# A change to a kernel

A Trainium2 kernel in Tile. Each change is traced through the code before it is run; then its result is given, and at the end why.

## The reference

~~~python
import math
import jax, jax.numpy as jnp
from jax import lax
import numpy as np
D_MODEL = 1024
BATCH = 1
SEQ = 512
DEPTH = 1
HEAD_DIM = 64
SWA_HEADS = 8
SWA_KV_HEADS = 2
SWA_GROUP = SWA_HEADS // SWA_KV_HEADS
WINDOW = 128
DIFF_HEADS = 4
DIFF_VDIM = 2 * HEAD_DIM
BLOCK = 128
D_FF = 2816
CONV_WIDTH = 3
RMS_EPS = 1e-6
NEG_INF = -1e30
SWA_Q = SWA_HEADS * HEAD_DIM
SWA_KV = SWA_KV_HEADS * HEAD_DIM
DIFF_QK = DIFF_HEADS * 2 * HEAD_DIM
DIFF_V = DIFF_HEADS * DIFF_VDIM
IN_COLS = SWA_Q + 2 * SWA_KV + 2 * DIFF_QK + DIFF_V + 2 * D_MODEL
kernel_name = "hybrid_swa_sink_diffattn_alibi_convffn_adaln"
def _rmsnorm(x, g):
    xf = x.astype(jnp.float32)
    y = xf * lax.rsqrt(jnp.mean(xf * xf, axis=-1, keepdims=True) + RMS_EPS)
    return (y * g.astype(jnp.float32)).astype(x.dtype)
def _alibi_slopes(n):
    return jnp.array([2.0 ** (-8.0 * (i + 1) / n) for i in range(n)], dtype=jnp.float32)
def _sliding_window_attention(q, k, v, sinks, slopes):
    b, s, _, d = q.shape
    nb = s // BLOCK
    qb = q.reshape(b, nb, BLOCK, SWA_KV_HEADS, SWA_GROUP, d)
    def with_prev(t):
        tb = t.reshape(b, nb, BLOCK, SWA_KV_HEADS, d)
        prev = jnp.concatenate([jnp.zeros_like(tb[:, :1]), tb[:, :-1]], axis=1)
        return jnp.concatenate([prev, tb], axis=2)
    kb, vb = with_prev(k), with_prev(v)
    scores = jnp.einsum('bnqkgd,bnskd->bnkgqs', qb, kb).astype(jnp.float32) * (d ** -0.5)
    qi = jnp.arange(BLOCK)[:, None]
    kj = jnp.arange(2 * BLOCK)[None, :]
    delta = qi + BLOCK - kj
    key_pos = jnp.arange(nb)[:, None, None] * BLOCK - BLOCK + kj[None]
    valid = (delta >= 0) & (delta < WINDOW) & (key_pos >= 0)
    bias = -slopes[:, :, None, None] * delta.astype(jnp.float32)
    scores = jnp.where(valid[None, :, None, None], scores + bias, NEG_INF)
    sink = jnp.broadcast_to(sinks.astype(jnp.float32).reshape(SWA_KV_HEADS, SWA_GROUP, 1, 1),
                            scores.shape[:-1] + (1,))
    probs = jax.nn.softmax(jnp.concatenate([scores, sink], axis=-1), axis=-1)[..., :-1]
    out = jnp.einsum('bnkgqs,bnskd->bnqkgd', probs.astype(v.dtype), vb)
    return out.reshape(b, s, SWA_HEADS * d)
def _diff_attention(q, k, v, lam, lam_init, subln_g, slopes):
    b, s = q.shape[:2]
    nb = s // BLOCK
    qb = jnp.moveaxis(q.reshape(b, nb, BLOCK, DIFF_HEADS, 2, HEAD_DIM), 1, 0)
    key_pos = jnp.arange(s)
    scale = HEAD_DIM ** -0.5
    def block_fn(args):
        qblk, n = args
        scores = jnp.einsum('bqhmd,bshmd->bhmqs', qblk, k).astype(jnp.float32) * scale
        q_pos = n * BLOCK + jnp.arange(BLOCK)
        delta = q_pos[:, None] - key_pos[None, :]
        scores = scores - slopes[:, None, None, None] * delta.astype(jnp.float32)
        scores = jnp.where(delta >= 0, scores, NEG_INF)
        p = jax.nn.softmax(scores, axis=-1)
        a = p[:, :, 0] - lam * p[:, :, 1]
        return jnp.einsum('bhqs,bshe->bqhe', a.astype(v.dtype), v)
    out = lax.map(block_fn, (qb, jnp.arange(nb)))
    out = jnp.moveaxis(out, 0, 1).reshape(b, s, DIFF_HEADS, DIFF_VDIM)
    out = _rmsnorm(out, subln_g) * (1.0 - lam_init)
    return out.reshape(b, s, DIFF_V)
def _conv_ffn(h, w_up, conv_w, conv_b, w_down):
    u = h @ w_up
    a, g = jnp.split(u, 2, axis=-1)
    s = a.shape[1]
    ap = jnp.pad(a, ((0, 0), (CONV_WIDTH - 1, 0), (0, 0)))
    a = ap[:, 0:s] * conv_w[0] + ap[:, 1:s + 1] * conv_w[1] + ap[:, 2:s + 2] * conv_w[2] + conv_b
    return (jax.nn.gelu(a, approximate=False) * g) @ w_down
def setup_inputs(seed: int = 0) -> dict:
    key = jax.random.key(seed)
    ks = jax.random.split(key, 20)
    nrm = lambda k, shape, s: jax.random.normal(k, shape, jnp.float32) * s
    D = D_MODEL
    return {
        "x": nrm(ks[0], (BATCH, SEQ, D), 1.0),
        "c": nrm(ks[1], (BATCH, D), 1.0),
        "w_ada": nrm(ks[2], (DEPTH, D, 6 * D), 0.5 * D ** -0.5),
        "b_ada": nrm(ks[3], (DEPTH, 6 * D), 0.02),
        "norm1_g": 1.0 + nrm(ks[4], (DEPTH, D), 0.02),
        "w_in": nrm(ks[5], (DEPTH, D, IN_COLS), D ** -0.5),
        "swa_sinks": nrm(ks[6], (DEPTH, SWA_HEADS), 1.0),
        "diff_lambda": nrm(ks[7], (DEPTH, 4, HEAD_DIM), 0.1),
        "diff_subln_g": 1.0 + nrm(ks[8], (DEPTH, DIFF_VDIM), 0.02),
        "w_branch_swa": nrm(ks[9], (DEPTH, SWA_Q, D), SWA_Q ** -0.5),
        "w_branch_diff": nrm(ks[10], (DEPTH, DIFF_V, D), DIFF_V ** -0.5),
        "w_out": nrm(ks[11], (DEPTH, D, D), D ** -0.5),
        "norm2_g": 1.0 + nrm(ks[12], (DEPTH, D), 0.02),
        "w_up": nrm(ks[13], (DEPTH, D, 2 * D_FF), D ** -0.5),
        "conv_w": nrm(ks[14], (DEPTH, CONV_WIDTH, D_FF), CONV_WIDTH ** -0.5),
        "conv_b": nrm(ks[15], (DEPTH, D_FF), 0.02),
        "w_down": nrm(ks[16], (DEPTH, D_FF, D), D_FF ** -0.5),
        "final_g": 1.0 + nrm(ks[17], (D,), 0.02),
    }
def reference(x, c, w_ada, b_ada, norm1_g, w_in, swa_sinks, diff_lambda, diff_subln_g,
              w_branch_swa, w_branch_diff, w_out, norm2_g, w_up, conv_w, conv_b, w_down, final_g):
    b, s, _ = x.shape
    sizes = [SWA_Q, SWA_KV, SWA_KV, DIFF_QK, DIFF_QK, DIFF_V, D_MODEL, D_MODEL]
    points = [int(p) for p in np.cumsum(sizes)[:-1]]
    slopes_swa = _alibi_slopes(SWA_HEADS).reshape(SWA_KV_HEADS, SWA_GROUP)
    slopes_diff = _alibi_slopes(DIFF_HEADS)
    cs = jax.nn.silu(c)
    for l in range(DEPTH):
        mod = cs @ w_ada[l] + b_ada[l]
        shift1, scale1, gate1, shift2, scale2, gate2 = [m[:, None, :] for m in jnp.split(mod, 6, axis=-1)]
        h = _rmsnorm(x, norm1_g[l]) * (1.0 + scale1) + shift1
        proj = h @ w_in[l]
        qa, ka, va, qd, kd, vd, ga, gd = jnp.split(proj, points, axis=-1)
        out_a = _sliding_window_attention(
            qa.reshape(b, s, SWA_HEADS, HEAD_DIM),
            ka.reshape(b, s, SWA_KV_HEADS, HEAD_DIM),
            va.reshape(b, s, SWA_KV_HEADS, HEAD_DIM),
            swa_sinks[l], slopes_swa)
        lam_init = 0.8 - 0.6 * math.exp(-0.3 * l)
        lp = diff_lambda[l].astype(jnp.float32)
        lam = jnp.exp(jnp.sum(lp[0] * lp[1])) - jnp.exp(jnp.sum(lp[2] * lp[3])) + lam_init
        out_d = _diff_attention(
            qd.reshape(b, s, DIFF_HEADS, 2, HEAD_DIM),
            kd.reshape(b, s, DIFF_HEADS, 2, HEAD_DIM),
            vd.reshape(b, s, DIFF_HEADS, DIFF_VDIM),
            lam, lam_init, diff_subln_g[l], slopes_diff)
        merged = (jax.nn.sigmoid(ga) * (out_a @ w_branch_swa[l])
                  + jax.nn.sigmoid(gd) * (out_d @ w_branch_diff[l]))
        x = x + gate1 * (merged @ w_out[l])
        h2 = _rmsnorm(x, norm2_g[l]) * (1.0 + scale2) + shift2
        x = x + gate2 * _conv_ffn(h2, w_up[l], conv_w[l], conv_b[l], w_down[l])
    return _rmsnorm(x, final_g)
_drawn_inputs = setup_inputs
def setup_inputs(seed=0):
    import zlib
    import numpy as np
    out = dict(_drawn_inputs(seed))
    spreads = {}
    factors = {'norm1_g': 8.0,
     'swa_sinks': 100.505,
     'diff_lambda': 3.973,
     'diff_subln_g': 27.309,
     'norm2_g': 8.0,
     'conv_b': 22.233,
     'final_g': 24.826}
    for name, (base, spread) in spreads.items():
        noise = np.random.default_rng([zlib.crc32(name.encode()), seed]).standard_normal(out[name].shape)
        drawn = base * np.exp(spread * noise) if base else spread * noise
        out[name] = __import__('jax').numpy.asarray(drawn.astype(out[name].dtype))
    for name, factor in factors.items():
        out[name] = (out[name] * factor).astype(out[name].dtype)
    return out
~~~

## The kernel

This version passes the check below. Parts that the changes do not touch are left out, as marked.

~~~python
from contextlib import ExitStack
import concourse.bass as bass
import concourse.tile as tile
from concourse import mybir
from concourse.masks import make_identity
from concourse._compat import with_exitstack
F32 = mybir.dt.float32
F32R = mybir.dt.float32r
AF = mybir.ActivationFunctionType
ALU = mybir.AluOpType
PSUM = bass.MemoryType.PSUM
P = 128
D = 1024
S = 512
KT = D // P
NT = S // P
DFF = 2816
FT = DFF // P
EPS = 1e-6
NEG = -1e30
LAM_INIT = 0.2
SWA_PAIRS = 4
DIFF_HEADS = 4
WB = 3
HP = 100000
ST = 6
ADA_LAG = 1
ADA_EVERY = 8
ADA_EASY = 20
ROW_BEHIND = {0: -3, 4: -2}
ADA_START = 4
V_LAG = 13
STAT_LAG = 10
NORM_LAG = 16
SWA_FILL = (2, 2, 5, 2, 2, 2, 2, 3)
DIFF_FILL = (3, 2, 4, 2)
WARM_FIRST = 3
WARM_EARLY = 5
WARM = 8
COL_KA = 512
COL_VA = 640
COL_QD = 768
COL_KD = 1280
COL_VD = 1792
COL_GA = 2304
COL_GD = 3328
@with_exitstack
def kernel_body(
    ctx: ExitStack,
    tc: tile.TileContext,
    x: bass.AP,
    c: bass.AP,
    w_ada: bass.AP,
    b_ada: bass.AP,
    norm1_g: bass.AP,
    w_in: bass.AP,
    swa_sinks: bass.AP,
    diff_lambda: bass.AP,
    diff_subln_g: bass.AP,
    w_branch_swa: bass.AP,
    w_branch_diff: bass.AP,
    w_out: bass.AP,
    norm2_g: bass.AP,
    w_up: bass.AP,
    conv_w: bass.AP,
    conv_b: bass.AP,
    w_down: bass.AP,
    final_g: bass.AP,
    out: bass.AP,
):
    nc = tc.nc
    xd, wada, win, wout, wup, wdown = x[0], w_ada[0], w_in[0], w_out[0], w_up[0], w_down[0]
    wba, wbd, od = w_branch_swa[0], w_branch_diff[0], out[0]
    def pool(name, bufs=1, space=None, stack=ctx):
        kw = {} if space is None else {"space": space}
        return stack.enter_context(tc.tile_pool(name=name, bufs=bufs, reuse_waits="tile", **kw))
    cpool = pool("const")
    big = pool("big")
    wp = pool("w")
    ps = pool("ps", space=PSUM)
    def bank(tag, bufs, shape, name, dt=F32):
        return ps.tile(shape, dt, tag=tag, bufs=bufs, name=name)
    def fbank(name):
        return bank("f", 2, [P, S], name)
    def sbank(name, shape=(P, S)):
        return bank("s", 3, list(shape), name)
    def tbank(name, shape=(P, S)):
        return bank("t", 2, list(shape), name)
    def vbank(name):
        return bank("v", 1, [P, S], name)
    def raw_tile(shape, name):
        return wp.tile(shape, F32, tag="raw", bufs=4, name=name)
    splits = []
    def split_pair(raw, shape, name):
        hi = wp.tile(shape, F32R, tag="whi", bufs=WB, name=name + "_h")
        lo = wp.tile(shape, F32R, tag="wlo", bufs=WB, name=name + "_l")
        splits.append(split(hi, lo, raw))
        return hi, lo
    def split(hi, lo, src):
        cast = nc.scalar.copy(hi, src)
        return cast, nc.vector.tensor_sub(lo, src, hi.bitcast(F32))
    def mm3(o, lh, ll, rh, rl, start, stop):
        nc.tensor.matmul(o, lh, rh, start=start, stop=False)
        nc.tensor.matmul(o, lh, rl, start=False, stop=False)
        nc.tensor.matmul(o, ll, rh, start=False, stop=stop)
    def mm3_rows(groups):
        for a, b, start, stop in ((0, 0, True, False), (0, 1, False, False), (1, 0, False, True)):
            for o, lhs, rhs in groups:
                nc.tensor.matmul(o, lhs[a], rhs[b], start=start, stop=stop)
    ones = cpool.tile([P, P], F32, name="ones")
    nc.gpsimd.memset(ones, 1.0)
    ident = cpool.tile([P, P], F32, name="ident")
    make_identity(nc, ident)
    warm = cpool.tile([P, 1], F32, name="warm")
# ... lines 115 to 140 left out
    acc6 = {i: (fbank, sbank, vbank)[(0, 0, 1, 2, 1, 1)[i]](f"a{i}") for i in DONE}
    ones4 = ones.unsqueeze(1).to_broadcast([P, 4, P])
    def keep_warm(n):
        while n:
# ... lines 145 to 208 left out
    pc8 = tbank("pc8", (P, 8))
# ... lines 210 to 216 left out
    pc = tbank("pc", (P, NR))
# ... lines 218 to 225 left out
    ac, mods, wts = {}, {}, {}
    def ac_first(gi, b):
        a = pp.tile([P, 2, P], F32, tag=f"ac{b}", bufs=2, name=f"ac{gi}_{b}")
# ... lines 229 to 233 left out
        ac.setdefault(gi, {})[b] = a
    def ac_ops(gi, low):
# ... lines 236 to 239 left out
        for n, kk in enumerate(order):
            if gi == 1 and n == 2:
                low()
            a = ac[gi][kk % 2]
            nc.vector.scalar_tensor_tensor(a, aw[:, :, kk], cs[:, kk : kk + 1], a, ALU.mult, ALU.add)
        nc.vector.tensor_add(ac[gi][0], ac[gi][0], ac[gi][1])
# ... lines 246 to 256 left out
    def early_mod(gi):
        pa = tbank(f"pa{gi}", (P, 2, P))
        direct(pa, 0, gi, (6, 7))
        return pa
    def reduce_mod(gi, early=None):
        pa = early or tbank(f"pa{gi}", (P, 2, P))
        for j in range(2):
            if early:
                if j:
                    direct(pa, 1, gi, (6, 7))
                nc.tensor.matmul(pa[:, j], ac[gi][0][:, j], ones, start=False, stop=True)
            else:
                nc.tensor.matmul(pa[:, j, 0:1], ac[gi][0][:, j], ones[:, 0:1], start=True, stop=True)
        return pa
    def finish_mod(k, pa):
        m = pp.tile([P, 16], F32, tag="mod", bufs=3, name=f"mod{k}")
        last = nc.vector.scalar_tensor_tensor(
# ... lines 274 to 280 left out
        return last
# ... lines 282 to 307 left out
    def h_turn(k):
        pts[k] = tbank(f"xt{k}")
# ... lines 310 to 312 left out
        hf = pp.tile([P, S], F32, tag="hf", bufs=2, name=f"hf{k}")
# ... lines 314 to 320 left out
    def mm_k(k, part):
        wh, wl = wts[k]
        last = k == KT - 1
        if part == (2 if last else 1):
            return
        for i in DONE:
            for p in (1, 2) if last and part else (0, 1) if part == 0 and not last else (part,):
                lhs, rhs = ((wh, hTh), (wl, hTh), (wh, hTl))[p]
                nc.tensor.matmul(
                    acc6[i], lhs[:, i * P : (i + 1) * P], rhs[k], start=k == 0 and p == 0, stop=last and p == 2
# ... lines 331 to 343 left out
    pts[0] = tbank("xt0")
# ... lines 345 to 348 left out
    pa0 = tbank("pa0", (P, 2, P))
# ... lines 350 to 401 left out
            if gi and gi + 2 < KT:
                ac_first(gi + 2, 1)
                ac_first(gi + 2, 0)
            if gi:
                h_turn(gi + 1)
            last_mod = finish_mod(gi + 1, pa)
            if gi:
                split_lo(gi + 1, 0)
                split_lo(gi + 1, 1)
            h_tile(gi + 1)
        mm_k(gi, 2)
    man.close()
    p1.close()
    at = ExitStack()
    ap = pool("att", stack=at)
    qa = big.tile([P, 4, 2, S], F32R, tag="qa", name="qa")
    ka = big.tile([P, 2, S], F32R, tag="kvA", name="ka")
    va = big.tile([P, 4, P], F32, tag="kvB", name="va")
    outa = [big.tile([P, 4, S], F32R, tag=f"out{g}", name=f"outa{g}") for g in "hl"]
    def evac(hi, lo, src, scale=None):
        if scale is None:
            nc.scalar.copy(hi, src)
            nc.vector.tensor_sub(lo, src, hi.bitcast(F32))
        else:
            nc.scalar.activation(hi, src, AF.Copy, scale=scale)
            return nc.vector.scalar_tensor_tensor(lo, src, scale, hi.bitcast(F32), ALU.mult, ALU.subtract)
    def evac_q(i):
        return evac(qa[:, i, 0], qa[:, i, 1], acc6[i], qsc[:, i : i + 1])
    evac_q(0)
    evac(ka[:, 0], ka[:, 1], acc6[4])
    evac_q(2)
    vT = ap.tile([P, S], F32, tag="tmp", bufs=2, name="vaT")
    nc.scalar.copy(vT, acc6[5])
    read_q1 = evac_q(1)
    def turn_va():
        pv = tbank("pva")
        for t in range(NT):
            nc.tensor.transpose(pv[:, t * P : (t + 1) * P], vT[:, t * P : (t + 1) * P], ident)
        nc.scalar.copy(va, pv.rearrange("p (t d) -> p t d", t=NT))
    pcv = tbank("pcv", (P, 88))
    nc.tensor.transpose(pcv, crow, ident[:88, :88])
    cv = cpool.tile([P, P], F32, name="cv")
    nc.vector.tensor_copy(cv[:, :88], pcv)
    def load_cols(src, col, name):
        r = raw_tile([P, KT, P], name)
        nc.sync.dma_start(r, src[:, col : col + P].rearrange("(a p) n -> p a n", p=P))
        return split_pair(r, [P, KT, P], name)
    def proj(o, wts, rh, rl, sl=slice(0, S)):
        wh, wl = wts
        for k in range(KT):
            mm3(o[:, sl], wh[:, k], wl[:, k], rh[:, k, sl], rl[:, k, sl], k == 0, k == KT - 1)
    man = ExitStack()
    man.enter_context(tc.manual_schedule(engines={nc.tensor.engine}))
    units, loaded, later = [], [], []
    current, tick = [], [0]
    def prefetch():
        while units and len(loaded) < 2:
            load, run = units.pop(0)
            loaded.append((load(), run))
    def fill(n):
        for _ in range(n):
            if not current:
                prefetch()
                if loaded:
                    wts, run = loaded.pop(0)
                    current.append(run(wts))
                    if tick[0]:
                        prefetch()
            if tick[0] == 7:
                prefetch()
            if current:
                try:
                    next(current[0])
                except StopIteration:
                    current.clear()
            for e in list(later):
                e[0] -= 1
                if e[0] <= 0:
                    later.remove(e)
                    e[1]()
# ... lines 482 to 489 stand in the diff
            mm3(o, wh[:, k, cl], wl[:, k, cl], rhs[0][k0 + k], rhs[1][k0 + k], k == 0, k == nk - 1)
            if k < nk - 1:
                yield
    hT = (hTh, hTl)
    class Pair:
        pass
    def swa_scores(i, blocks):
        if 0 in blocks:
            c = pairs[i] = Pair()
            c.mx, c.nm, c.lsum, c.es = (
                ap.tile([P, 2, NT], F32, tag=t, bufs=2, name=f"{t}{i}") for t in ("mx", "nm", "lsum", "es")
            )
            c.sb = [ap.tile([P, 2, P], F32, tag="st0", bufs=2, name=f"st{i}_0")]
            c.sb += [ap.tile([P, 2, 256], F32, tag="st", bufs=ST, name=f"st{i}_{n}") for n in range(1, NT)]
            c.pT = []
        c = pairs[i]
        sps = {
            (g, j): vbank(f"sw{i}_{g}_{j}").rearrange("p (a q) -> p a q", a=2)
            if len(blocks) == NT and (g, j) == (1, 1) else sbank(f"sw{i}_{g}_{j}", (P, 2, 256))
            for g in sorted({n // 2 for n in blocks}) for j in range(2)
        }
        for n in blocks:
            w = P if n == 0 else 2 * P
            k0 = max(0, n - 1) * P
            qs, ks = slice(n * P, (n + 1) * P), slice(k0, k0 + w)
            mm3_rows([
                (
                    sps[n // 2, j][:, n % 2, :w],
                    [qa[64 * j : 64 * j + 64, i, b, qs] for b in range(2)],
                    [ka[64 * j : 64 * j + 64, b, ks] for b in range(2)],
                )
                for j in range(2)
# ... lines 522 to 527 stand in the diff
                        c.sb[n][:, j, :w], sps[n // 2, j][:, n % 2, :w], dsw[:, 256 - w : 256], 1.0, -3e38, ALU.add, ALU.max,
                        c.mx[:, j, n : n + 1],
                    )
    def swa_softmax(i):
        with tc.high_priority(offset=HP):
            c = pairs[i]
            for j in range(2):
                h = i + 4 * j
                slope = 2.0 ** -(h + 1)
                nc.vector.tensor_scalar(c.nm[:, j], c.mx[:, j], -slope, nsink[:, h : h + 1], ALU.mult, ALU.min)
                nc.scalar.activation(c.es[:, j], c.nm[:, j], AF.Exp, bias=sink[:, h : h + 1])
                for n in range(NT):
                    w = P if n == 0 else 2 * P
                    nc.scalar.activation(
                        c.sb[n][:, j, :w], c.sb[n][:, j, :w], AF.Exp, bias=c.nm[:, j, n : n + 1], scale=slope,
                        accum_out=c.lsum[:, j, n : n + 1],
                    )
                nc.vector.tensor_add(c.lsum[:, j], c.lsum[:, j], c.es[:, j])
                nc.vector.reciprocal(c.lsum[:, j], c.lsum[:, j])
                for n in range(NT):
# ... lines 548 to 557 stand in the diff
                kb, n = 2 * b + m // 2, 2 * b + m // 2 + m % 2
                off = (kb - max(0, n - 1)) * P
# ... lines 560 to 568 stand in the diff
                rows = slice(64 * j, 64 * j + 64)
                nc.tensor.matmul(
                    o[rows, kb * P : kb * P + w], va[:, kb, rows],
                    pairs[i].pT[j][:, kb * 256 : kb * 256 + w],
                    start=kb == 0, stop=kb == 3, tile_position=(0, 64 * j),
                )
        with tc.high_priority(offset=HP), tc.issue_after(pairs[3].divided.ins) if i == 2 else ExitStack():
            evac(outa[0][:, i], outa[1][:, i], o)
    heads = {}
    def add_head(h):
        def q(wts):
            t = heads[h] = ap.tile([P, 6, S], F32R, tag="qkv", bufs=2, name=f"qkv{h}")
            o = fbank(f"pq{h}")
            yield from steps(o, wts, hT, KT)
            evac(t[:, 0], t[:, 1], o, 2.0 ** (2 * h - 1))
        def k(wts):
            t = heads[h]
            o = fbank(f"pk{h}")
            yield from steps(o, wts, hT, KT)
            evac(t[:, 2], t[:, 3], o)
        def v(wts):
            t = heads[h]
            o = fbank(f"pw{h}")
            yield from steps(o, wts, hT, KT)
            vT = ap.tile([P, S], F32, tag="tmp", bufs=2, name=f"vT{h}")
            with tc.high_priority(offset=HP):
                nc.scalar.copy(vT, o)
            def turn():
                pv = tbank(f"pv{h}")
                for m in range(NT):
                    nc.tensor.transpose(pv[:, m * P : (m + 1) * P], vT[:, m * P : (m + 1) * P], ident)
                evac(t[:, 4], t[:, 5], pv)
            after(V_LAG, turn)
        for run, col in ((q, COL_QD), (k, COL_KD), (v, COL_VD)):
            units.append((lambda col=col: load_cols(win, col + h * P, f"w{col}_{h}"), run))
    AW = 384
    def diff_scores(*ss):
        ops = []
        for s in ss:
            h, n = divmod(s, NT)
            t = heads[h]
            w = (n + 1) * P
            if n == 0:
                firsts[h] = [sbank(f"sd{h}_{m}", (P, 2, 256)) for m in range(2)]
            sps = [
                firsts[h][m][:, n, :w] if n < 2 else (vbank if n + m == 4 else sbank)(f"sd{h}_{n}_{m}")[:, :w]
                for m in range(2)
            ]
            mm3_rows([
                (
                    sps[m],
                    [t[64 * m : 64 * m + 64, b, n * P : (n + 1) * P] for b in range(2)],
                    [t[64 * m : 64 * m + 64, 2 + b, :w] for b in range(2)],
                )
                for m in range(2)
            ])
            ops.append((s, sps, w))
        for s, sps, w in ops:
            h, n = divmod(s, NT)
            mx = ap.tile([P, 2], F32, tag="dmx", bufs=3, name=f"dmx{h}_{n}")
            pm = []
            for m in range(2):
                st = ap.tile([P, w], F32, tag="st", bufs=ST, name=f"sd{h}_{n}_{m}")
                with tc.high_priority(offset=HP):
                    nc.vector.tensor_tensor_reduce(
                        st, sps[m], ddf[:, 512 - w : 512], 1.0, -3e38, ALU.add, ALU.max, mx[:, m : m + 1]
                    )
                pm.append(st)
            scored[s] = mx, pm
    def diff_softmax(*ss):
        with tc.high_priority(offset=HP):
            for s in ss:
                nc.vector.tensor_scalar_mul(scored[s][0], scored[s][0], -(2.0 ** (-2 * (s // NT + 1))))
            behind = ExitStack()
            for s in ss:
                h, n = divmod(s, NT)
                slope = 2.0 ** (-2 * (h + 1))
                mx, pm = scored[s]
                lsum = ap.tile([P, 2], F32, tag="dls", bufs=3, name=f"dls{h}_{n}")
                for m in range(2):
                    exp = nc.scalar.activation(
                        pm[m], pm[m], AF.Exp, bias=mx[:, m : m + 1], scale=slope, accum_out=lsum[:, m : m + 1]
                    )
                nc.vector.reciprocal(lsum, lsum)
                nc.vector.tensor_mul(lsum[:, 1:2], lsum[:, 1:2], nlam)
                nc.vector.tensor_scalar_mul(pm[1], pm[1], lsum[:, 1:2])
                last = nc.vector.scalar_tensor_tensor(pm[0], pm[0], lsum[:, 0:1], pm[1], ALU.mult, ALU.add)
                probs[s] = pm[0]
                behind.enter_context(tc.issue_after(exp.ins))
                behind.enter_context(tc.issue_after(last.ins))
            behind.close()
    def diff_transpose(s):
        h, n = divmod(s, NT)
        if n == 0:
            aTs[h] = [ap.tile([P, 1664], F32R, tag=g, bufs=2, name=f"{g}{h}") for g in ("aTh", "aTl")]
        tp = tbank(f"td{h}_{n}")
        for k in range(n + 1):
            nc.tensor.transpose(tp[:, k * P : (k + 1) * P], probs[s][:, k * P : (k + 1) * P], ident)
        hi, lo = (a.rearrange("p (b q) -> p b q", q=P)[:, n : 4 * n + 1 : 3] for a in aTs[h])
        with tc.high_priority(offset=HP):
            evac(hi, lo, tp[:, : (n + 1) * P].rearrange("p (k q) -> p k q", q=P))
    def diff_values(h):
        t, (aTh, aTl) = heads[h], aTs[h]
        o = vbank(f"od{h}")
        for k in range(NT):
            q0 = k * P
            mm3(
                o[:, q0:], t[:, 4, k * P : (k + 1) * P], t[:, 5, k * P : (k + 1) * P],
                aTh[:, k * AW + q0 : k * AW + 512], aTl[:, k * AW + q0 : k * AW + 512],
                k == 0, k == NT - 1,
            )
        sq = ap.tile([P, S], F32, tag="tmp", bufs=2, name=f"sq{h}")
        of = ap.tile([P, S], F32, tag="of", bufs=2, name=f"of{h}")
        nc.scalar.activation(sq, o, AF.Square)
        nc.scalar.activation(of, o, AF.Copy, scale=sublnc)
        def stats():
            pss = tbank(f"pss{h}", (P, NT))
            for n in range(NT):
# ... lines 687 to 700 stand in the diff
        r = raw_tile([P, 2, S], f"ra{idx}{hf}_{k}")
        nc.sync.dma_start(r, wada[k * P : (k + 2) * P, c0 : c0 + S].rearrange("(a p) n -> p a n", p=P))
        return r
    def ada_rows():
        todo = [(idx, hf, k) for idx in range(4) for hf in range(2) for k in range(0, KT, 2)]
        r = ada_load(*todo[0])
        yield
        for (idx, hf, k), job in zip(todo, todo[1:] + [None]):
            nxt = ada_load(*job) if job else None
            if k == 0:
                ac = big.tile([P, S], F32, tag=("sq2", "g2b1")[hf], name=f"arow{idx}{hf}")
            if idx == 0 and hf == 1 and k in ROW_BEHIND:
                hold = tc.issue_after(pairs[sorted(pairs)[ROW_BEHIND[k]]].divided.ins)
# ... lines 714 to 720 stand in the diff
                    if k + a == 0:
                        nc.vector.tensor_scalar_mul(ac, r[:, a], cc)
# ... lines 723 to 729 stand in the diff
    def ada_spread(idx, hf, ac):
        pr = tbank(f"pr{idx}{hf}", (P, P))
        for g in range(4):
            gs = slice(32 * g, 32 * g + 32)
            nc.tensor.matmul(
                pr[gs], ones[:, gs], ac[:, g * P : (g + 1) * P], start=True, stop=True, tile_position=(0, 32 * g)
            )
        row = big.tile([P, P], F32, tag="g2b0", name=f"row{idx}{hf}")
        with tc.high_priority(offset=HP):
            spread.append(nc.scalar.copy(row, pr))
        nc.gpsimd.dma_start(
            mod_rows[idx, hf * S : (hf + 1) * S].rearrange("(g n) -> g n", g=4), row[0:P:32]
        )
    pair_w = {}
    def add_gate_a(j):
        def gate(wts):
            o = fbank(f"pga{j}")
            yield from steps(o, wts, hT, KT)
            nc.scalar.activation(ta[:, j], o, AF.Tanh, scale=0.5)
        def load():
            if j % 2 == 0:
                r = raw_tile([P, 4, 2 * P], f"wba{j}")
                for a in range(2):
                    nc.sync.dma_start(
                        r[64 * a : 64 * a + 64],
                        wba[256 * a : 256 * a + 256, j * P : (j + 2) * P].rearrange("(i p) n -> p i n", p=64),
                    )
                with tc.issue_after(spread[-1].ins) if j == 0 else ExitStack():
                    pair_w["a"] = split_pair(r, [P, 4, 2 * P], f"wba{j}")
            return pair_w["a"]
        def branch(wts):
            o = fbank(f"pA{j}")
            rhs = [[outa[b][:, k] for k in range(4)] for b in range(2)]
            yield from steps(o, wts, rhs, 4, cl=slice(j % 2 * P, j % 2 * P + P))
# ... lines 764 to 769 stand in the diff
    add_head(1)
    with tc.issue_after(last_mod.ins):
        prefetch()
    fill(SWA_FILL[0])
    swa_scores(0, (0, 1))
    with tc.issue_after(pairs[0].last.ins):
        fill(SWA_FILL[1])
        swa_scores(0, (2, 3))
    with tc.issue_after(pairs[0].last.ins):
        swa_softmax(0)
        fill(1)
        evac_q(3)
        turn_va()
        fill(SWA_FILL[2] - 1)
    for i in range(SWA_PAIRS):
# ... lines 785 to 803 stand in the diff
        add_gate_a(j)
    diff_scores(0, 1)
    diff_softmax(0, 1)
    fill(DIFF_FILL[0])
    for s in range(4 * DIFF_HEADS):
        h, n = divmod(s, NT)
        if n == 0 and 0 < h < 3:
            add_head(h + 1)
        elif s == 12:
            add_gate_a(2)
            add_gate_a(3)
# ... lines 815 to 823 stand in the diff
            fill(DIFF_FILL[3])
# ... lines 825 to 830 stand in the diff
    at.close()
    bp = pool("mlp")
    def gpart(i, shape, name, dt=F32):
        return bp.tile(shape, dt, tag=f"gT{i}", name=name)
    mg = [[bp.tile([P, 2, S], F32R, tag="gx", bufs=5, name=f"mg{i}{b}") for b in "hl"] for i in range(2)]
    mg += [[bp.tile([P, 2, S], F32R, tag="gx", bufs=5, name="mg2h"), bp.tile([P, 2, S], F32R, tag="y", name="mg2l")]]
    mg += [[bp.tile([P, 2, S], F32R, tag="fgb", name="mg3h"), gpart(5, [P, 2, S], "mg3l", F32R)]]
    mgh, mgl = ([mg[k // 2][b][:, k % 2] for k in range(KT)] for b in range(2))
    tdall = gpart(2, [P, 3, S], "tdall")
    tds = {}
    def add_gate_d(j):
        def gate(wts):
            o = fbank(f"pgd{j}")
            yield from steps(o, wts, hT, KT)
            tds[j] = tdall[:, j % 3]
            nc.scalar.activation(tds[j], o, AF.Tanh, scale=0.5)
        units.append((lambda: load_cols(win, COL_GD + j * P, f"wgd{j}"), gate))
    def add_merge(j):
        def load():
            if j % 2 == 0:
                r = raw_tile([P, 4, 2 * P], f"wbd{j}")
                nc.sync.dma_start(r, wbd[:, j * P : (j + 2) * P].rearrange("(i p) n -> p i n", p=P))
                wb = gpart(3, [P, 2, 4, 2 * P], f"wbd{j}", F32R)
                wh, wl = wb[:, 0], wb[:, 1]
                split(wh, wl, r)
                pair_w["d"] = wh, wl
            return pair_w["d"]
        def branch(wts):
            o = sbank(f"pB{j}")
            rhs = [[outd[b][:, k] for k in range(4)] for b in range(2)]
            yield from steps(o, wts, rhs, 4, cl=slice(j % 2 * P, j % 2 * P + P))
            td = tds[j]
            nc.vector.scalar_tensor_tensor(td, td, 1.0, o, ALU.add, ALU.mult)
            nc.vector.tensor_add(td, td, ta[:, j])
            split(mgh[j], mgl[j], td)
        units.append((load, branch))
    for j in range(KT):
        add_gate_d(j)
        if j:
            add_merge(j - 1)
    add_merge(KT - 1)
    while units or loaded or current or later:
        fill(1)
    for _ in ada:
        fill(1)
    while later:
        fill(1)
    man.close()
    def brow(dst, src):
        nc.gpsimd.dma_start(dst, src.partition_broadcast(P))
    TAIL = 3
    xnp = [gpart(i, [P, 2, D], f"xn{i}") for i in range(2)]
    g1b = gpart(4, [P, D], "g1b")
    g1bias = xnp[0][:, 0]
    brow(g1b, mod_rows[0])
    brow(g1bias, b_ada[0, 2 * D : 3 * D])
    nc.vector.tensor_add(g1b, g1b, g1bias)
    nc.vector.tensor_scalar_mul(g1b, g1b, 0.5)
    m2 = bp.tile([40, P], F32, name="m2")
    nc.gpsimd.dma_start(m2[0:16, :], mod_rows[1:3].rearrange("r (a p) -> (r a) p", p=P))
    nc.gpsimd.dma_start(m2[16:32, :], b_ada[0, 3 * D : 5 * D].rearrange("(a p) -> a p", p=P))
    nc.gpsimd.dma_start(m2[32:40, :], norm2_g[0].rearrange("(a p) -> a p", p=P))
    pm2 = tbank("pm2", (P, 40))
    nc.tensor.transpose(pm2, m2, ident[:40, :40])
    c2 = bp.tile([P, 40], F32, name="c2")
    nc.vector.tensor_copy(c2, pm2)
    nc.vector.tensor_add(c2[:, 0:16], c2[:, 0:16], c2[:, 16:32])
    s2c, a2c = c2[:, 0:8], c2[:, 8:16]
    nc.vector.scalar_tensor_tensor(a2c, a2c, 1.0, c2[:, 32:40], ALU.add, ALU.mult)
    nc.vector.tensor_scalar_mul(a2c, a2c, -0.5)
    x1 = big.tile([P, NT, D], F32, tag="qa", name="x1")
    for t in range(NT):
        nc.sync.dma_start(x1[:, t], xd[t * P : (t + 1) * P, :])
    def eight(name):
        return [
            [tbank(name + "0"), tbank(name + "1")],
            [fbank(name + "2"), fbank(name + "3")],
            [sbank(name + "4"), sbank(name + "5")],
            [sbank(name + "6"), vbank(name + "7")],
        ]
# ... lines 911 to 946 left out
    def add_and_stat(acc, dst, x, wpool, name):
        ss = []
        for hf in range(2):
# ... lines 950 to 956 left out
            ss.append(s1)
# ... lines 958 to 976 left out
    def load_a(J, h):
        R[J, "a1%d" % (h + 1)] = load_raw(raw_tile([P, 4, 256], f"wa{J}_{h}"), [(J, 0, h)])
# ... lines 979 to 988 left out
    def cast_w(J, name):
        W[J, name] = [
            wp.tile([P, 4, 256], F32R, tag=g, bufs=WB, name=f"{name}_{J}_{g}") for g in ("whi", "wlo")
# ... lines 992 to 1013 left out
    with tc.issue_after(splits[-3][0].ins), tc.issue_after(splits[-3][1].ins):
        prep(0, "m5", (m5w[:, 0], m5w[:, 1]))
    with tc.issue_after(first_low[1].ins):
# ... lines 1017 to 1023 left out
    bU1 = [sbank("up4"), vbank("up5")]
# ... lines 1025 to 1030 left out
    def psum(J, name):
        if name in ("m5", "p3"):
            b, h = bV, J % 2
        elif name == "p2":
# ... lines 1035 to 1064 left out
    def behind(J, name):
# ... lines 1066 to 1071 left out
        for u in range(2):
# ... lines 1073 to 1075 left out
            elif name == "m5":
                nc.scalar.copy(g2[:, u], o[u])
            elif name == "m6":
                nc.scalar.copy(a[:, u, hi], o[u])
            elif name == "p2":
                nc.vector.tensor_add(a[:, u, lo], a[:, u, lo], o[u])
            elif name == "m7":
                nc.vector.scalar_tensor_tensor(g2[:, u], g2[:, u], -1.0, o[u], ALU.mult, ALU.subtract)
            elif name == "p3":
                nc.vector.tensor_add(a[:, u, hi], a[:, u, hi], o[u])
            elif name == "p4":
                nc.vector.scalar_tensor_tensor(cc[:, lo], o[u], -1.0, cc[:, lo], ALU.mult, ALU.mult)
            elif name == "c22":
# ... lines 1089 to 1094 left out
        for hf in hfs:
# ... lines 1096 to 1098 left out
        for hf in hfs:
# ... lines 1100 to 1106 left out
        for hf in hfs:
# ... lines 1108 to 1123 left out
    def turn2(t, g):
        tp = tbank(f"th{t}_{g}", (P, 2, 256))
# ... lines 1126 to 1139 left out
    def early(g, part):
# ... lines 1141 to 1144 left out
        elif part == "vec":
            mod_one(src, tps[g], g, 1, True)
        elif part == "hi":
# ... lines 1148 to 1157 left out
    last = range(KT - TAIL, KT)
# ... lines 1159 to 1168 left out
    for k in last:
# ... lines 1170 to 1176 left out
    for k in last:
# ... lines 1178 to 1185 left out
    for k in last:
# ... lines 1187 to 1189 left out
    out_step(3, last[0], (0,))
    tps = {g: turn2(0, g) for g in (0, 1)}
    for k in last[1:]:
        out_step(3, k, (0,))
    for k in last:
# ... lines 1195 to 1250 left out
    bV += [tbank("up6"), tbank("up7")]
# ... lines 1252 to 1354 left out
    for x in range(2):
        prep(*ahead.pop(0))
    rows_at = {30: 0, 37: 1, 44: 2}
    for i, (J, name) in enumerate(slots):
# ... lines 1359 to 1364 left out
        while loads and loads[0][0] <= J + 1:
            loads.pop(0)[1]()
# ... lines 1367 to 1386 left out
        if ahead:
            prep(*ahead.pop(0))
# ... lines 1389 to 1437 left out
    first = {"m1", "m5", "m6", "m7"}
# ... lines 1439 to 1456 left out
    def after_pass(name):
# ... lines 1458 to 1462 left out
        elif name == "m6":
# ... lines 1464 to 1471 left out
        elif name == "m7":
# ... lines 1473 to 1486 left out
        elif name == "p3":
# ... lines 1488 to 1498 left out
        elif name == "p2":
# ... lines 1500 to 1512 left out
    def last_square(u, sl=slice(0, S)):
        sq = big.tile([P, S], F32, tag="sq2", name=f"sqe{u}_{sl.start}")
        s1 = bp.tile([P, 1], F32, tag="ss2", bufs=8, name=f"sse{u}_{sl.start}")
# ... lines 1516 to 1570 left out
    def prepare(i, g):
        name, _, w_of, a_of, add, extra = passes[i]
# ... lines 1573 to 1585 left out
    def multiply(i, g, u, sl=slice(0, S), own=None, fresh=False):
# ... lines 1587 to 1590 left out
        for q in range(n):
            first_mm = q == 0 and (fresh or name in first and g == 0)
            bank2 = own or bank2
            last_mm = g == len(grp) - 1 and q == n - 1
            for x, (a, b) in enumerate(((ah, wh), (ah, wl), (al, wh))):
                nc.tensor.matmul(
                    bank2[u][:, sl], a[:, q, cu], b[:, q, sl], start=first_mm and x == 0, stop=last_mm and x == 2,
                    skip_group_check=name not in first,
# ... lines 1599 to 1603 left out
    for i in range(len(passes)):
        for g in range(NG):
            prepare(i, g)
            for _ in range(EACH.get(i, (0,) * NG)[g]):
# ... lines 1608 to 1618 left out
        else:
            tasks = after_pass(passes[i][0])
            if i < 2:
                for _ in tasks:
# ... lines 1623 to 1628 left out
def kernel(**inputs):
# ... lines 1630 to 1634 left out
    for name in _INS:
        a = _np.ascontiguousarray(inputs[name])
        arrays[f"in_{name}_dram"] = a
        args.append(nc.dram_tensor(f"in_{name}_dram", a.shape, mybir.dt.from_np(a.dtype), kind="ExternalInput").ap())
    for i, (shape, dtype) in enumerate(_OUTS):
        dt = mybir.dt.from_np(_np.dtype(dtype))
        args.append(nc.dram_tensor(f"out_{i}_dram", shape, dt, kind="ExternalOutput").ap())
# ... lines 1642 to 1645 left out
~~~

## The check

Each version is built for the chip and then run in the instruction-level simulator with its race detector on. The run must end, and the outputs must be finite and agree with the reference within bounds. A version can fail by a data race, a semaphore race, a deadlock, NaN or inf, wrong values, a read of memory that it has not written, or a refusal by the build. The simulator fills memory that was never written with NaN and refuses most reads of bytes that still belong to an earlier tile. Tile gives a tile its slot at its first write; tiles of one tag take their slots in the order in which the code first writes them, while other ready work may be reordered; a deadlock over slots is found when the kernel is built. The race detector takes semaphore waits and drains, with what follows from them, as order. Queue order serves between TensorE's matmuls and transposes, except in the row-tile case below; on another engine it does not order a compute instruction's write after an earlier compute instruction's read, whatever the distance. It also counts as data races, when nothing orders them, two engines on one PSUM bank and 32-partition quadrant, reads included; two matmuls from different row tiles of one tiling mode into one bank and quadrant; and two Pool instructions in which different Q7 cores both read or both write the same 16 partitions, the cores being counted from each operand's start partition. A wait on an engine's compute instruction covers its earlier compute instructions. Most reads of SBUF or PSUM bytes last written under another tensor's name are refused, padding included.

## Change 1, to the kernel above

~~~diff
--- before.py
+++ after.py
@@ -482,8 +482,13 @@
             tick[0] += 1
             if tick[0] >= ADA_START and tick[0] % ADA_EVERY == 0:
                 next(ada, None)
+    beside = {"row": [], "sum": [], "norm": []}
     def after(n, fn):
         later.append([n, fn])
+    def flush(*kinds):
+        for kind in kinds:
+            while beside[kind]:
+                beside[kind].pop(0)()
     def steps(o, wts, rhs, nk, k0=0, cl=slice(0, P)):
         wh, wl = wts
         for k in range(nk):
@@ -522,6 +527,8 @@
             ])
         for n in blocks:
             w = P if n == 0 else 2 * P
+            if n == 2:
+                c.first = c.last
             for j in range(2):
                 with tc.high_priority(offset=HP):
                     c.last = nc.vector.tensor_tensor_reduce(
@@ -548,10 +555,12 @@
                     w = P if n == 0 else 2 * P
                     sb = c.sb[n][:, j, :w]
                     c.divided = nc.vector.tensor_scalar_mul(sb, sb, c.lsum[:, j, n : n + 1])
-    def swa_transpose(i, j):
+    def swa_transpose(i, j, halves=(0, 1)):
         c = pairs[i]
-        pt = ap.tile([P, 1024], F32, tag="aTh" if j == 0 else "aTl", bufs=2, name=f"pT{i}_{j}")
-        for b in range(2):
+        if 0 in halves:
+            c.pT.append(ap.tile([P, 1024], F32, tag="aTh" if j == 0 else "aTl", bufs=2, name=f"pT{i}_{j}"))
+        pt = c.pT[j]
+        for b in halves:
             wb = 512 if b == 0 else 384
             tp = tbank(f"tp{i}_{j}_{b}")
             for m in range(wb // P):
@@ -560,9 +569,8 @@
                 nc.tensor.transpose(tp[:, m * P : (m + 1) * P], c.sb[n][:, j, off : off + P], ident)
             with tc.high_priority(offset=HP):
                 c.copied = nc.scalar.copy(pt[:, b * 512 : b * 512 + wb], tp[:, :wb])
-        c.pT.append(pt)
     def swa_values(i):
-        o = vbank(f"oa{i}")
+        o = vbank(f"oa{i}") if i == 2 else tbank(f"oa{i}")
         for kb in (0, 2, 1, 3):
             w = P if kb == 3 else 2 * P
             for j in range(2):
@@ -687,14 +695,20 @@
                 nc.tensor.matmul(pss[:, n : n + 1], sq[:, n * P : (n + 1) * P], ones[:, 0:1], start=True, stop=True)
             rs = ap.tile([P, NT], F32, tag="drs", bufs=2, name=f"drs{h}")
             rstd_m2(rs, pss, NT, P, ap)
-            def spread():
+            def turn_norm():
                 rb = tbank(f"rb{h}")
                 for n in range(NT):
                     nc.tensor.transpose(rb[:, n * P : (n + 1) * P], rs[:, n : n + 1].to_broadcast([P, P]), ident)
                 nc.vector.tensor_mul(of, of, rb)
                 split(outd[0][:, h], outd[1][:, h], of)
-            after(NORM_LAG, spread)
-        after(STAT_LAG, stats)
+            if h < 3:
+                beside["norm"].append(turn_norm)
+            else:
+                after(NORM_LAG, turn_norm)
+        if h < 3:
+            beside["sum"].append(stats)
+        else:
+            after(STAT_LAG, stats)
     mod_rows = tc.dram_tile([4, D], F32, name="mod_rows")
     def ada_load(idx, hf, k):
         c0 = (2 + idx) * D + hf * S
@@ -714,7 +728,7 @@
             elif tick[0] > ADA_EASY:
                 hold = tc.high_priority(offset=HP // 2)
             else:
-                hold = tc.issue_after(read_q1.ins)
+                hold = tc.issue_after(pairs[0].first.ins)
             with hold:
                 for a in range(2):
                     cc = cs[:, k + a : k + a + 1]
@@ -723,7 +737,11 @@
                     else:
                         nc.vector.scalar_tensor_tensor(ac, r[:, a], cc, ac, ALU.mult, ALU.add)
             if k == KT - 2:
-                after(ADA_LAG, lambda idx=idx, hf=hf, ac=ac: ada_spread(idx, hf, ac))
+                row = lambda idx=idx, hf=hf, ac=ac: ada_spread(idx, hf, ac)
+                if group_ahead:
+                    beside["row"].append(row)
+                else:
+                    after(ADA_LAG, row)
             r = nxt
             yield
     spread = []
@@ -764,6 +782,7 @@
             nc.vector.scalar_tensor_tensor(ta[:, j], ta[:, j], 1.0, o, ALU.add, ALU.mult)
         units.append((lambda: load_cols(win, COL_GA + j * P, f"wga{j}"), gate))
         units.append((load, branch))
+    group_ahead = [1]
     pairs, firsts, scored, probs, aTs = {}, {}, {}, {}, {}
     ada = ada_rows()
     add_head(0)
@@ -785,19 +804,25 @@
         more = i + 1 < SWA_PAIRS
         fill(SWA_FILL[3])
         if more:
+            flush("row")
+            if i:
+                swa_values(i - 1)
             swa_scores(i + 1, range(NT))
-        swa_transpose(i, 0)
-        fill(SWA_FILL[4])
+        swa_transpose(i, 0, (0,))
+        fill(1)
+        swa_transpose(i, 0, (1,))
+        fill(SWA_FILL[4] - 1)
         swa_transpose(i, 1)
         fill(SWA_FILL[5])
         if more:
             with tc.issue_after(pairs[i].copied.ins):
                 swa_softmax(i + 1)
-        fill(SWA_FILL[6])
-        swa_values(i)
-        fill(SWA_FILL[7])
+        fill(SWA_FILL[6] + SWA_FILL[7])
     while units or loaded or current:
         fill(1)
+    flush("row")
+    swa_values(2)
+    swa_values(3)
     outd = [big.tile([P, 4, S], F32R, tag=f"kv{x}", name=f"outd{x}") for x in "AB"]
     ta = big.tile([P, KT, S], F32, tag="qa", name="ta")
     for j in range(2):
@@ -815,9 +840,21 @@
         fill(DIFF_FILL[1])
         nxt = (s + 1, s + 2) if n % 2 and s < 15 else ()
         if nxt:
+            flush("row")
             diff_scores(*nxt)
+        if n == 1:
+            diff_transpose(s)
         fill(DIFF_FILL[2])
-        diff_transpose(s)
+        if n == 2:
+            flush("sum")
+        elif n == 0:
+            flush("norm")
+        if n != 1:
+            diff_transpose(s)
+        if s == 13:
+            group_ahead.clear()
+        elif s > 13:
+            flush("row")
         diff_softmax(*nxt)
         if n == 0 and h:
             diff_values(h - 1)
@@ -825,6 +862,7 @@
     for j in range(4, KT):
         add_gate_a(j)
     fill(4)
+    flush("norm")
     diff_values(DIFF_HEADS - 1)
     while units or loaded or current:
         fill(1)
~~~

### Trace

1. Hunks in order.
- (a) `beside` and `flush`: Python queues for row, sum and norm jobs.
- (b) `c.first = c.last` at `n == 2`.
- (c) `swa_transpose` split by `halves`; `pT` tiles, tags aTh/aTl.
- (d) `swa_values`: `o` moves from the one "v" bank to a "t" bank, except for pair 2.
- (e) norm and stats of heads 0 to 2 go through `beside`.
- (f) `ada` hold moves from `read_q1` to `pairs[0].first`.
- (g) row spread is queued while `group_ahead` is non-empty.
- (h) SWA loop: values run one pair late.
- (i) Diff loop: flushes, earlier transpose for n=1, `group_ahead.clear()`.
- (j) `flush("norm")` before the last `diff_values`.

2. Ticks, needed by everything else. Before the SWA loop: 2+2+1+4 = 9. Each pair now spends 2+1+1+2+5 = 11, against 2+2+2+2+3 = 11 before. So the loop covers 9 to 53. The two heads need 6 units of 8 fills = 48, so `while units or loaded or current` adds nothing. `fill(DIFF_FILL[0])` gives 56, then each s takes 2+4+2 = 8, and s runs from 56+8s to 64+8s.

3. Does `pairs[0].first` exist when the hold is built? `ada` first runs at tick 8 and only loads. Its second step, at tick 16, is the only vector step with `tick[0]` at most 20. `swa_scores(0, (2, 3))` is traced at tick 4; at n=2 it copies `c.last`, left by the call with (0, 1). The attribute exists. For full calls, `c.last` was set at n=1 in the same call.

4. Can that hold close a cycle? `first` is a reduce of block 1, on VectorE, fed by score matmuls that PE issues before tick 4. The raw slot of the ada load is requested at tick 8, so loads needed by those scores come earlier in the "raw" order. Nothing that `first` needs lies behind the held op.

5. `ROW_BEHIND` lookups: steps (0,1,0) and (0,1,4) fall at ticks 48 and 64. At 48 pairs 0 to 3 exist, and index -3 gives pair 1, whose `divided` was set in the first trip. At 64 index -2 gives pair 2. Both defined.

6. `swa_transpose` indices. j=0, half 0: appends `pT[0]` and writes columns 0:512. Half 1 finds the same tile and writes 512:896. j=1 with both halves appends `pT[1]`. `swa_values` reads at most 768:896 for kb=3. Every byte read is written. `c.copied` ends as the last copy of j=1, before `tc.issue_after(pairs[i].copied.ins)`.

7. Which pairs get values, and do two aTh slots suffice? Trip 0: `if i` skips. Trip 1: values(0), then transposes(1). Trip 2: values(1), then transposes(2). Trip 3: no `more`, transposes(3). After the loop: values(2), values(3). pT2 takes the slot of pT0, whose reader is traced in trip 1; pT3 that of pT1, read in trip 2. `aTs[0]` follows pT2 and `aTs[1]` follows pT3, both read before the diff loop. No reader of an old tile sits behind the writer that waits for it.

8. Is `va` still whole for the late values? `outd` takes kvA and kvB and is first written in `turn_norm`, long after values(3) on the page. The slot then waits for its accessors. `ta` on "qa" likewise follows the scores.

9. The "t" bank. oa0, oa1 and oa3 take one of two banks. In trip 1 PE does values(0), scores(2), transposes(1). oa0 is freed by `evac`: a ScalarE copy, then a VectorE subtract which reads `hi`, so those two PSUM readers are ordered by data. Could the evacuation wait on a later PE instruction? It has no hold for i≠2. For i=2, `pairs[3].divided` comes from a softmax traced in trip 2, while values(2) is after the loop. No cycle.

10. Written bits in that bank: kb=0 with `start` clears the bank on each half's quadrants and writes columns 0:256. kb=2 overwrites 256:512, kb=1 adds on 128:384, kb=3 on 384:512. The PSUM page of the Trainium skill describes that clear-then-overwrite rule. The two j use disjoint quadrants and full K, so they are column tiles, not row tiles. All 512 columns are written before `evac`.

11. The "v" bank is now sw1_1_1, sw2_1_1, sw3_1_1, oa2, then sd0_3_1. Each score tile is freed by its vector reduce. acc6[3] sits there first; `evac_q(3)` is traced before the loop. Clean.

12. Row queue. Row (0,0) is queued at tick 40 in trip 2; trip 3 does not flush, and the flush after the loop runs at 53. "sq2" is rewritten only at tick 80. Row (0,1): queued 72, flushed at s=3; "g2b1" rewritten at 112. Row (1,0): queued 104, flushed at s=7; "sq2" rewritten 144. Row (1,1): queued 136 at the end of s=9, flushed at s=11; rewritten 176. Row (2,0): queued at tick 168, at the end of s=13, after `group_ahead.clear()`, so it goes to `later`. None is lost. Is `spread[-1]` non-empty when the load of `wba0` runs? That unit is added after the flush at 53. Yes.

13. Early transpose for n=1: s=1 uses `probs[1]`, from the initial softmax; s=5 uses the softmax traced at s=3. aTs exists from n=0. The "st" slots: `scores(2,3)` need four, with two free and two from s=0, whose transpose is already traced. At s=3 the tiles of s=2 are freed in the same way. Six hold.

14. Heads' sums. `diff_values(0)` at s=4 queues stats; flushed at s=6; norm queued, flushed at s=8. Head 1: 8, 10, 12. Head 2: 12, 14, and the flush before `diff_values(3)`. "of" with two slots: of2 at s=12 needs of0 freed, at s=8. of3 needs of1, freed at s=12.

15. "tmp" with two slots mixes sq and vT. vT2 is written at tick 112, turned about 125 in s=8; sq1 at tick 126 takes sq0's slot, read at s=6. vT3, about 144, takes vT2's. sq2, at 158, takes sq1's, read at s=10. sq3 takes vT3's, turned about 157. Head 3 keeps 10+16 = 26 fills, inside the 48 of gates 4 to 7 before `at.close()`.

16. Names: `turn_norm` replaces a local `spread`, so nothing shadows the list. `group_ahead` is bound before `ada` first runs, and closures read it at call time. `rstd_m2` is not printed, but its call is unchanged.

17. Weighing: no lost job, slot cycle or unordered access was found. The riskiest new access is the late read of pT and `va` in values(2) and values(3), closed by their place before `outd = [...]` and `diff_scores(0, 1)`. The arithmetic is unchanged. The forecast is a pass, the remaining risk being a scheduling deadlock in unprinted lines.

Verdict before the run: it passes the check (chance of passing: 88 in 100).

### Result

The version passed the check. It also gave the right result on a Trainium2 chip.

## Why change 1 passed

A near version produced NaN or inf:

~~~text
NonfiniteError: mod_rows_697 has 512 nan elements, 25%
~~~

From that version to this one:

~~~diff
--- before.py
+++ after.py
@@ -30,5 +30,4 @@
 ROW_BEHIND = {0: -3, 4: -2}
 ADA_START = 4
-ROW_BESIDE = 180
 V_LAG = 13
 STAT_LAG = 10
@@ -557,8 +556,10 @@
                     sb = c.sb[n][:, j, :w]
                     c.divided = nc.vector.tensor_scalar_mul(sb, sb, c.lsum[:, j, n : n + 1])
-    def swa_transpose(i, j):
+    def swa_transpose(i, j, halves=(0, 1)):
         c = pairs[i]
-        pt = ap.tile([P, 1024], F32, tag="aTh" if j == 0 else "aTl", bufs=2, name=f"pT{i}_{j}")
-        for b in range(2):
+        if 0 in halves:
+            c.pT.append(ap.tile([P, 1024], F32, tag="aTh" if j == 0 else "aTl", bufs=2, name=f"pT{i}_{j}"))
+        pt = c.pT[j]
+        for b in halves:
             wb = 512 if b == 0 else 384
             tp = tbank(f"tp{i}_{j}_{b}")
@@ -569,5 +570,4 @@
             with tc.high_priority(offset=HP):
                 c.copied = nc.scalar.copy(pt[:, b * 512 : b * 512 + wb], tp[:, :wb])
-        c.pT.append(pt)
     def swa_values(i):
         o = vbank(f"oa{i}") if i == 2 else tbank(f"oa{i}")
@@ -739,5 +739,5 @@
             if k == KT - 2:
                 row = lambda idx=idx, hf=hf, ac=ac: ada_spread(idx, hf, ac)
-                if tick[0] < ROW_BESIDE:
+                if group_ahead:
                     beside["row"].append(row)
                 else:
@@ -783,4 +783,5 @@
         units.append((lambda: load_cols(win, COL_GA + j * P, f"wga{j}"), gate))
         units.append((load, branch))
+    group_ahead = [1]
     pairs, firsts, scored, probs, aTs = {}, {}, {}, {}, {}
     ada = ada_rows()
@@ -808,6 +809,8 @@
                 swa_values(i - 1)
             swa_scores(i + 1, range(NT))
-        swa_transpose(i, 0)
-        fill(SWA_FILL[4])
+        swa_transpose(i, 0, (0,))
+        fill(1)
+        swa_transpose(i, 0, (1,))
+        fill(SWA_FILL[4] - 1)
         swa_transpose(i, 1)
         fill(SWA_FILL[5])
@@ -849,4 +852,8 @@
         if n != 1:
             diff_transpose(s)
+        if s == 13:
+            group_ahead.clear()
+        elif s > 13:
+            flush("row")
         diff_softmax(*nxt)
         if n == 0 and h:
~~~

The fragile place is the hand-over of the row jobs from `beside["row"]` to `after(ADA_LAG, row)`. The last `flush("row")` that a queued job can rely on must come after its append.

`fill(DIFF_FILL[3])` stands inside `if n == 0 and h:`, so the diff loop ends at tick 158, with the row flush of s=13 at tick 142. Row (idx, hf) is queued at 40+32(2idx+hf), so row (2,0) comes at tick 168, after the loop.

The near version tested `tick[0] < ROW_BESIDE`, with 180. 168 is below it, so that job joined a list which nothing empties any more, and its `dma_start` into `mod_rows` was never issued. Row (2,1), at 200, went to `later`. One half row is 512 values. The read `mod_rows[1:3]` holds 2048, and 512 is the message's 25%. The message names no job; the tick counts pin this one.

Here `group_ahead.clear()` at s=13 sends every later row to `later`, which `fill` and `while later:` run. Row (1,1), at 136, is taken by the flush of s=13. The added `elif s > 13` finds nothing to flush at these counts.

The deciding rule is from the code: a queued job runs only if a flush follows it. That the simulator fills never-written memory with NaN is stated under the check; the message reports the NaN elements.

The trace in hindsight. The forecast was right. Step 12 decided it, through `group_ahead.clear()`, but on wrong ticks.

Step 2, "each s takes 2+4+2 = 8": six, plus two only at s=4, 8 and 12.

Step 12: "flushed at s=7" is s=9, since tick 104 follows that flush at 102. "136 at the end of s=9, flushed at s=11" is within s=12, flushed at s=13. "168, at the end of s=13" is after the loop.

Step 15: vT2 "at tick 112" is 104, "turned about 125 in s=8" is 116 in s=9, and sq1 "at tick 126" is 112, before that turn; vT3 "about 144" is 130, turned at 142 not 157; sq2 "at 158" is 138. The slots still hold.

The result settles the doubt about slot deadlocks in unprinted lines.

To carry over. When jobs move to a list that only explicit flushes empty, count the tick of each append, reading the indentation of every `fill`, and check that a flush follows the last one.
